# A change to a kernel

A Trainium2 kernel in raw Bass. Each change is traced through the code before it is run; then its result is given, and at the end why.

## The inputs

From the reference program:

~~~python
D_MODEL = 1024
BATCH = 1
SEQ = 1024
DEPTH = 2
GRID_W = 64
CTX_LEN = 256
N_EVEN = (DEPTH + 1) // 2
N_ODD = DEPTH // 2
D_FF = -(-(8 * D_MODEL) // (3 * 256)) * 256
NORM_EPS = 1e-6
D_HY = D_MODEL // 2
HY_ORDER = 2
HY_SHORT = 3
HY_EMB = 33
HY_BANDS = (HY_EMB - 1) // 2
HY_FILTER_ORDER = 64
HY_FAST_DECAY = 0.3
HY_SLOW_DECAY = 1.5
HY_TARGET = 1e-2
MLA_HEADS = 8
MLA_NOPE = 64
MLA_ROPE = 32
MLA_V = 64
MLA_Q_RANK = 384
MLA_KV_RANK = 256
MLA_SCALE = (MLA_NOPE + MLA_ROPE) ** -0.5
ROPE_AXIS = MLA_ROPE // 2
ROPE_BASE = 10000.0
Q_BLOCK = 128
EVEN_IN = (HY_ORDER + 1) * D_HY + MLA_Q_RANK + MLA_KV_RANK + MLA_ROPE
EVEN_MIX = D_HY + MLA_HEADS * MLA_V
D_RNN = 1280
RG_BLOCKS = 10
RG_BW = D_RNN // RG_BLOCKS
RG_CONV = 4
RG_C = 8.0
kernel_name = 'hybrid_hyena_mla_rglru_flow_block'
~~~

The reference program's inputs, by name, type and shape:

~~~text
x: float32 [1, 1024, 1024]
c: float32 [1, 1024]
ctx: float32 [1, 256, 1024]
c_ctx: float32 [1024]
ada_w: float32 [2, 1024, 6144]
ada_b: float32 [2, 6144]
norm1_g: float32 [2, 1024]
norm2_g: float32 [2, 1024]
ffn_w_in: float32 [2, 1024, 5632]
ffn_w_out: float32 [2, 2816, 1024]
ev_w_in: float32 [1, 1024, 2208]
hy_short_w: float32 [1, 3, 1536]
hy_short_b: float32 [1, 1536]
hy_w1: float32 [1, 33, 64]
hy_b1: float32 [1, 64]
hy_w2: float32 [1, 64, 64]
hy_b2: float32 [1, 64]
hy_w3: float32 [1, 64, 1024]
hy_freq: float32 [1, 64]
hy_bias: float32 [1, 2, 512]
mla_q_norm_g: float32 [1, 384]
mla_w_uq: float32 [1, 384, 768]
mla_kv_norm_g: float32 [1, 256]
mla_w_ukv: float32 [1, 256, 1024]
mla_qk_g_q: float32 [1, 96]
mla_qk_g_k: float32 [1, 96]
ev_w_out: float32 [1, 1024, 1024]
rg_w_in: float32 [1, 1024, 2560]
rg_conv_w: float32 [1, 4, 1280]
rg_conv_b: float32 [1, 1280]
rg_w_a: float32 [1, 2, 10, 128, 128]
rg_b_a: float32 [1, 2, 1280]
rg_w_x: float32 [1, 2, 10, 128, 128]
rg_b_x: float32 [1, 2, 1280]
rg_lambda: float32 [1, 2, 1280]
rg_w_out: float32 [1, 1280, 1024]
~~~

## The kernel

This version passes the check below. Parts that the changes do not touch are left out, as marked.

~~~python
import math
from contextlib import ExitStack, contextmanager
import numpy as np
import concourse.bass as bass
from concourse import mybir
F32 = mybir.dt.float32
F32R = mybir.dt.float32r
ACT = mybir.ActivationFunctionType
ALU = mybir.AluOpType
AX_X = mybir.AxisListType.X
P = 128
D = 1024
KT = D // P
LAT, CTX = 1024, 256
T = LAT + CTX
NT = T // P
# ... lines 17 to 23 left out
Q_RANK, KV_RANK, ROPE = 384, 256, 32
NOPE, VD, HEADS = 64, 64, 8
QD = NOPE + ROPE
LT = (Q_RANK + KV_RANK) // P
MLA_SCALE = QD ** -0.5
D_RNN = 1280
RT = D_RNN // P
HID_F = 64
EMB = 33
GRID_W = 64
BANK = 512
CHUNKS = {T: [(0, 512), (512, 512), (1024, 256)], LAT: [(0, 512), (512, 512)]}
N_LAT, R_LAT, M_LAT = 1536, 12, 8
N_CTX, R_CTX, M_CTX = 384, 3, 2
ORDER_LAT = [0, 6, 1, 2, 3, 4, 5]
ORDER_CTX = [0, 4]
# ... lines 40 to 52 left out
SS0 = 2000
WS = KT * P
W0 = SS0 + T
S0 = W0 + 2 * WS
X0 = S0 + 4 * WS
H0 = X0 + KT * T
R0 = H0 + 2 * KT * T
END = (229368 - BASE) // 32 * 8
ATT0 = END - 4 * T
CONSTS = {}
_at = C0
for _name, _len in (("ident", P), ("ones", P), ("mods", 2 * 96), ("coef", 4 * 32), ("gains", 4 * KT), ("ada_b", 2 * 48),
                    ("hy_w", 12 * 3), ("hy_b", 12), ("hy_bias", 8), ("mlp", 3), ("cc", 16), ("silu_c", 16),
                    ("g_lat", 5), ("rg_w", 40), ("rg_b", 10), ("rg_ba", 40), ("rg_lam", 20), ("rg_sp", 80),
# ... lines 67 to 73 stand in the diff
FFN_PAIRS = GROUPS * 3
PHASES = [Phase("ev_in", 9, 9), Phase("ev_out", 4, 4), Phase("ffn0", FFN_PAIRS, GROUPS * 6),
          Phase("rg_in", RT, 3 * RT), Phase("rg_out", KT, KT // 2), Phase("ffn1", FFN_PAIRS, GROUPS * 6)]
PH = {}
_w = _a = 0
for _p in PHASES:
# ... lines 80 to 84 left out
class Steps:
    def __init__(self, eng, sem):
        self.eng, self.sem, self.n, self.extra = eng, sem, 0, 0
# ... lines 88 to 96 left out
        before = self.n
# ... lines 98 to 102 left out
class Kernel:
    def __init__(self, nc, ctx, dram):
        self.nc, self.ctx, self.d, self.placed = nc, ctx, dram, {}
        self.bank = ctx.enter_context(nc.psum_tensor("bank", [P, 8, BANK], F32))
        self.acc = [self.bank[:, 3 * s:3 * s + 3, :].rearrange("p b n -> p (b n)") for s in range(2)]
        self.w = [self.at(f"w_raw{s}", W0 + s * WS, [P, WS]) for s in range(2)]
        self.w_hi = [self.at(f"w_hi{s}", S0 + 2 * s * WS, [P, WS], F32R) for s in range(2)]
        self.w_lo = [self.at(f"w_lo{s}", S0 + (2 * s + 1) * WS, [P, WS], F32R) for s in range(2)]
        self.x = self.at("x", X0, [P, KT, T])
        self.h_hi = self.at("h_hi", H0, [P, KT, T], F32R)
        self.h_lo = self.at("h_lo", H0 + KT * T, [P, KT, T], F32R)
        self.ss = self.at("ss", SS0, [P, T])
        self.c = c = {name: self.at("c_" + name, at, [P, n]) for name, (at, n) in CONSTS.items()}
        self.ident, self.ones, self.mods, self.coef = c["ident"], c["ones"], c["mods"], c["coef"]
        self.gains, self.ada_b, self.cc, self.silu_c = c["gains"], c["ada_b"], c["cc"], c["silu_c"]
        self.hy_w, self.hy_b, self.hy_bias, self.mlp = c["hy_w"], c["hy_b"], c["hy_bias"], c["mlp"]
        self.g_lat, self.stat, self.rstd = c["g_lat"], c["stat"], c["rstd"]
        self.rg_w, self.rg_b, self.rg_ba = c["rg_w"], c["rg_b"], c["rg_ba"]
        self.rg_lam, self.rg_sp = c["rg_lam"], c["rg_sp"]
        self.w_full = [self.sem(f"weights_landed{s}") for s in range(2)]
        self.split_hi = [self.sem(f"weights_hi{s}") for s in range(2)]
        self.split_lo = [self.sem(f"weights_lo{s}") for s in range(2)]
        self.half_done, self.hi_ready, self.h_mid = self.sem("half_done"), self.sem("hi_ready"), self.sem("h_mid")
        self.acc_full = [self.sem(f"sums_ready{s}") for s in range(2)]
        self.acc_free = [self.sem(f"sums_read{s}") for s in range(2)]
        self.stat_full, self.ms_ready, self.sd_ready = self.sem("stat_full"), self.sem("ms_ready"), self.sem("sd_ready")
        self.diag_ready, self.bc_full, self.rr_ready = self.sem("diag_ready"), self.sem("bc_full"), self.sem("rr_ready")
        self.xr_ready, self.h_ready = self.sem("xr_ready"), self.sem("h_ready")
        self.x_new, self.sq_ready, self.ss_done = self.sem("x_new"), self.sem("sq_ready"), self.sem("ss_done")
        self.sqs = 0
    def at(self, name, word, shape, dt=F32):
        key = (word, tuple(shape), str(dt))
        if key not in self.placed:
            self.placed[key] = self.nc.alloc_sbuf_tensor_at(name, shape, dt, offset=BASE + 4 * word)
        return self.placed[key]
    def sem(self, name):
        return self.ctx.enter_context(self.nc.semaphore(name))
# ... lines 140 to 151 left out
def split_hi(k, e, s, pair, sem, count):
    e.wait_ge(k.w_full[s], pair * 16 + 16)
    e.wait_ge(sem, count)
    e.activation(k.w_hi[s][:, :], k.w[s][:, :], ACT.Copy).then_inc(k.split_hi[s], 1)
# ... lines 156 to 159 left out
def product(k, e, s, out, kt, rhs, tokens, at=0, stride=P, first=True, last=True, ready=None, base=0):
    for kk in range(kt):
# ... lines 162 to 165 left out
        passes = ((k.w_hi[s], hi), (k.w_hi[s], lo), (k.w_lo[s], hi))
        for n, (w, x) in enumerate(passes):
            for c, m in CHUNKS[tokens]:
                mm = e.matmul(out[:, c:c + m], w[:, c1:c1 + P], x[:, c:c + m],
                              start=(first and kk == 0 and n == 0), stop=(last and kk == kt - 1 and n == 2))
    return mm
def item(k, e, s, pair, use, rhs, tokens, ready=None, base=0):
    e.wait_ge(k.split_lo[s], pair + 1)
    e.wait_ge(k.acc_free[s], use + 1)
    product(k, e, s, k.acc[s], KT, rhs, tokens, ready=ready, base=base).then_inc(k.acc_full[s], 1)
NORM_TILES = [NT, NT, NT, LAT // P]
class Norm:
    def __init__(self, k, n):
        self.n, self.tiles = n, NORM_TILES[n]
        self.tokens = self.tiles * P
        self.chunks = CHUNKS[self.tokens]
        self.diag = k.at(f"diag{n}", R0, [P, T])
        self.rr = k.at(f"rr{n}", R0 + T, [P, T])
        self.xr = k.at(f"xr{n}", R0 + 2 * T, [P, 2, T])
        self.diags = sum(NORM_TILES[:n])
        self.bcs = sum(len(CHUNKS[t * P]) for t in NORM_TILES[:n])
        self.h_base = n * KT
    def tensor(self, k, e):
        if k.sqs:
            e.wait_ge(k.ss_done, k.sqs)
        for j in range(self.tiles):
            mm = e.matmul(k.bank[:, 6, j:j + 1], k.ss[:, j * P:(j + 1) * P], k.ones[:, 0:1], start=True, stop=True)
        mm.then_inc(k.stat_full, 1)
# ... lines 194 to 199 left out
    def vector(self, k, e, steps):
        t = self.tiles
        e.wait_ge(k.stat_full, self.n + 1)
        e.tensor_scalar(k.stat[:, 0:t], k.bank[:, 6, 0:t], 1.0 / D, EPS, ALU.mult, ALU.add).then_inc(k.ms_ready, 1)
# ... lines 204 to 208 left out
        e.wait_ge(k.rr_ready, self.bcs + len(self.chunks))
        def low(kk):
            e.wait_ge(k.hi_ready, self.h_base + kk + 1)
            e.tensor_tensor(k.h_lo[:, kk, 0:self.tokens], self.xr[:, kk % 2, 0:self.tokens],
                            k.h_hi[:, kk, 0:self.tokens].bitcast(F32), ALU.subtract).then_inc(k.h_ready, 1)
        for kk in range(KT):
# ... lines 215 to 221 left out
    def scalar(self, k, e):
# ... lines 223 to 228 left out
        for kk in range(KT):
            e.wait_ge(k.xr_ready, self.h_base + kk + 1)
            for who, (c0, c1) in enumerate(((0, LAT), (LAT, T))[:1 + (self.tokens > LAT)]):
                at = (n * 2 + who) * 2 * KT + kk
                half = self.xr[:, kk % 2, c0:c1]
# ... lines 234 to 240 left out
class Stream:
    def __init__(self, k):
        words = KT * ADA_M * P
        assert H0 + 30080 + ADA_M * P <= END - words and words <= 4 * WS
        self.w = [k.at(f"ada_w{s}", at, [P, KT, ADA_M * P]) for s, at in enumerate((S0, END - words))]
        self.full = [k.sem(f"ada_landed{s}") for s in range(2)]
        self.sums = [k.sem(f"ada_sums{s}") for s in range(2)]
        self.read = [k.sem(f"ada_read{s}") for s in range(2)]
        self.stored = [k.sem(f"ada_stored{s}") for s in range(2)]
        self.columns = [k.sem(f"ada_columns{s}") for s in range(2)]
        self.row = [k.at(f"ada_row{s}", H0 + 28544 + s * ADA_M * P, [P, ADA_M * P]) for s in range(2)]
        self.out = [k.bank[0:2, 4 + s, 0:ADA_M * P] for s in range(2)]
        self.turned = [k.bank[:, 4 + s, ADA_M * P:ADA_M * (P + 2)] for s in range(2)]
        self.made = self.copied = 0
# ... lines 255 to 261 left out
    def products(self, k, e, count):
        with e.Fori(0, count) as n:
            i = n + self.made
            for s in range(2):
                e.wait_ge(self.full[s], i * 16 + 16)
                e.wait_ge(self.stored[s], i + 1)
                for kk in range(KT):
                    mm = e.matmul(self.out[s], k.silu_c[:, 2 * kk:2 * kk + 2], self.w[s][:, kk, :],
                                  start=(kk == 0), stop=(kk == KT - 1))
                mm.then_inc(self.sums[s], 1)
            for s in range(2):
                e.wait_ge(self.read[s], i + 1)
                for m in range(ADA_M):
                    tr = e.matmul(self.turned[s][:, 2 * m:2 * m + 2], self.row[s][0:2, m * P:(m + 1) * P],
# ... lines 276 to 289 left out
    def coefficients(self, k, e, steps):
# ... lines 291 to 293 left out
        bias = k.ada_b[:, :].unsqueeze(2).to_broadcast([P, 96, 2])
        steps(e.tensor_tensor(mods, mods, bias, ALU.add))
        for n in range(4):
            gain = k.gains[:, n * KT:(n + 1) * KT]
            for who in range(2):
                shift = mods[:, 24 * n:24 * n + 8, who]
                scale = mods[:, 24 * n + 8:24 * n + 16, who]
# ... lines 301 to 304 left out
def butterfly_lat(e, steps, x, y, t):
# ... lines 306 to 311 left out
    def scale(o, a, c, lag=0):
# ... lines 313 to 345 left out
SPREAD_LAT = {0: (0,), 6: (1,), 1: (2, 3), 2: (4, 5), 3: (6, 7), 4: (8, 9), 5: (10, 11)}
SPREAD_CTX = {0: (0,), 4: (2, 3)}
# ... lines 348 to 366 left out
def prologue(k):
# ... lines 368 to 392 left out
    landed, w3_landed, mm_full, arg_ready = k.sem("f_landed"), k.sem("f_w3_landed"), k.sem("f_sums"), k.sem("f_arg")
# ... lines 394 to 398 left out
    before = [sum(npos[p] for p, _ in jobs[:j]) for j in range(5)]
    with nc.Block() as block:
# ... lines 401 to 419 left out
        def _(e):
# ... lines 421 to 424 left out
            for c, n in CHUNKS[T]:
                mm = e.matmul(k.acc[0][0:HID_F, c:c + n], w12[0:EMB, 0:HID_F], zin[0:EMB, c:c + n], start=True, stop=True)
# ... lines 427 to 430 left out
            for c, n in CHUNKS[T]:
                mm = e.matmul(k.acc[0][0:HID_F, c:c + n], w12[0:HID_F, HID_F:2 * HID_F], tmp[0:HID_F, c:c + n],
# ... lines 433 to 436 left out
            for order in range(2):
# ... lines 438 to 446 left out
                for j in (2 * order, 2 * order + 1):
                    part = jobs[j][0]
                    e.wait_ge(xh_ready, j + 1)
                    residues, spread = (ORDER_LAT, SPREAD_LAT) if part == "lat" else (ORDER_CTX, SPREAD_CTX)
# ... lines 451 to 460 left out
        def _(e):
# ... lines 462 to 483 left out
            for order in range(2):
                for t in range(NT):
                    g = order * NT + t
                    e.wait_ge(tile_full, g + 1)
                    e.tensor_tensor(hw[:, t, :], k.bank[:, 6 + g % 2, :], win[:, t, :], ALU.mult).then_inc(hw_ready, 1)
                e.wait_ge(hw_ready, (order + 1) * NT)
# ... lines 490 to 496 left out
                e.sem_inc(xh_ready, 1)
                e.wait_ge(spec_full, before[j + 1])
                butterfly_ctx(e, steps, hw[:, M_LAT:NT], xh)
                e.sem_inc(xh_ready, 1)
# ... lines 501 to 503 left out
        def _(e):
# ... lines 505 to 508 left out
            e.activation(sp[:, 20:40], sp[:, 0:20], ACT.Exp, scale=-1.0).then_inc(acts, 1)
# ... lines 510 to 519 left out
            for j, (part, order) in enumerate(jobs):
# ... lines 521 to 524 left out
                for pos in range(npos[part]):
# ... lines 526 to 528 left out
                    e.activation(spec[:, 2 * pos:2 * pos + 2, :], k.bank[:, b:b + 2, :], ACT.Copy).then_inc(spec_read, 1)
# ... lines 530 to 536 left out
        def _(e):
            for s in range(2):
                e.sem_inc(ada.stored[s], 1)
# ... lines 540 to 546 left out
def even_in(k):
# ... lines 548 to 557 left out
    with nc.Block() as block:
# ... lines 559 to 568 left out
        def _(e):
            norm.scalar(k, e)
            split_hi(k, e, 0, w0, k.acc_full[0], 1)
            with e.Fori(0, HP) as i:
                for s in range(2):
# ... lines 574 to 576 left out
                    e.activation(uc[:, s, :], k.acc[s][:, 0:T], ACT.Identity, scale=taps[:, i * 2 + s, 1:2],
                                 bias=k.hy_b[:, bass.ds(i * 2 + s, 1)]).then_inc(centre, 1)
            for j in range(LT + 1):
# ... lines 580 to 583 left out
                if j < LT:
                    e.activation(lat[:, j, :], k.acc[s][:, 0:T], ACT.Copy).then_inc(k.acc_free[s], 1)
                else:
                    e.activation(rope[0:ROPE, :], k.acc[s][0:ROPE, 0:T], ACT.Copy).then_inc(k.acc_free[s], 1)
        @block.vector
        def _(e):
# ... lines 590 to 592 left out
            with steps.loop(HP, 6) as i:
                for s in range(2):
# ... lines 595 to 608 left out
                    e.sem_inc(done, 1)
# ... lines 610 to 612 left out
        def _(e):
            e.sem_inc(uc_free, 2)
            with e.Fori(0, HP) as i:
                for s in range(2):
# ... lines 617 to 619 left out
                    e.sem_inc(uc_free, 1)
def rotate(e, steps, x, out, cos, sin, t1, heads):
    shape = [P, heads, ROPE]
    steps(e.tensor_tensor(t1, x, cos.unsqueeze(1).to_broadcast(shape), ALU.mult))
    halves = lambda a: a.rearrange("p h (g c) -> p h g c", g=2)
    sb = halves(sin.unsqueeze(1).to_broadcast(shape))
    xv, ov = halves(x), halves(out)
    return t1, xv, sb
def latents(k):
    nc, d = k.nc, k.d
    lat = k.at("lat", R0, [P, LT, T])
# ... lines 631 to 642 stand in the diff
    at = R0 + 8000
    assert at + 5056 <= END
    qb = k.at("qb", at, [P, 2, HEADS, QD])
    kb = k.at("kb", at + 1536, [P, 2, HEADS, QD])
    sqq = k.at("sqq", at + 3072, [P, HEADS, QD])
    sqk = k.at("sqk", at + 3840, [P, HEADS, NOPE])
    sqr = k.at("sqr", at + 4352, [P, ROPE])
    krow = k.at("krow", at + 4384, [P, 1, ROPE])
    kout = k.at("kout", at + 4416, [P, 1, ROPE])
    st = k.at("st", at + 4448, [P, 8])
    ss = k.at("hs", at + 4456, [P, 32])
    rcur = k.at("rcur", at + 4488, [P, 2, P])
    t1 = k.at("rot1", S0 + 2560, [P, HEADS, ROPE])
    t2 = k.at("rot2", S0 + 2816, [P, HEADS, ROPE])
    landed, folded = k.sem("m_landed"), k.sem("m_folded")
    cur, sq_ready = [k.sem(f"m_cur{s}") for s in range(2)], k.sem("m_sq")
    sums, tr_full = k.sem("m_sums"), k.sem("m_tr")
    ms, sd, hsq, hss, hsd, vout, tok = (k.sem("m_" + n) for n in ("ms", "sd", "hsq", "hss", "hsd", "v", "tok"))
    freed = [k.sem(f"m_freed{s}") for s in range(2)]
    steps_sem = k.sem("m_steps")
    HH = HEADS // 2
    qps = lambda s: k.bank[:, 4 * s:4 * s + 2, 0:HH * QD].rearrange("p b (h c) -> p b h c", c=QD)
    kvps = lambda s: k.bank[:, 4 * s + 2:4 * s + 4, :].rearrange("p b (h c) -> p b h c", c=NOPE + VD)
    two = lambda a: a.rearrange("p (b h) c -> p b h c", b=2)
# ... lines 667 to 679 stand in the diff
                    e.tensor_copy(lcur[:, s, :, :], lat[:, :, bass.ds(i * 256 + s * P, P)]).then_inc(cur[s], 1)
                    e.tensor_copy(rcur[0:ROPE, s, :], rope[0:ROPE, bass.ds(i * 256 + s * P, P)]).then_inc(cur[s], 1)
        @block.tensor
        def _(e):
            e.wait_ge(folded, 5)
            with e.Fori(0, NT // 2) as i:
                for s in range(2):
                    e.wait_ge(freed[s], i * 2 + 2)
                    e.wait_ge(cur[s], i * 2 + 2)
                    for half in range(2):
                        for kk in range(3):
                            e.matmul(k.bank[:, 4 * s + half, 0:HH * QD], lcur[:, s, kk, :],
# ... lines 692 to 698 stand in the diff
                        c = 384 if kk < 3 else 386
                        mm = e.matmul(k.bank[:, 4 * s, c:c + 1], sqc[:, s, kk, :], k.ones[:, 0:1],
                                      start=kk in (0, 3), stop=kk in (2, 4))
                    mm.then_inc(sums, 1)
                for s in range(2):
                    e.wait_ge(tok, i * 2 + (s + 1))
                    e.wait_ge(vout, i * 2 + (s + 1))
                    for h in range(HEADS):
                        e.transpose(k.bank[0:QD, 4 * s + h // 4, (h % 4) * P:(h % 4 + 1) * P], qb[:, s, h, :], k.ident[:, :])
                    for h in range(HEADS):
                        mm = e.transpose(k.bank[0:QD, 4 * s + 2 + h // 4, (h % 4) * P:(h % 4 + 1) * P], kb[:, s, h, :],
                                         k.ident[:, :])
                    mm.then_inc(tr_full, 1)
        @block.scalar
        def _(e):
            with e.Fori(0, NT // 2) as i:
                for s in range(2):
                    e.wait_ge(cur[s], i * 2 + 2)
                    e.activation(sqc[:, s, :, :], lcur[:, s, :, :], ACT.Square).then_inc(sq_ready, 1)
                for s in range(2):
                    e.wait_ge(ms, i * 2 + (s + 1))
                    e.activation(st[:, 2:4], st[:, 0:2], ACT.Sqrt).then_inc(sd, 1)
                    e.wait_ge(hss, i * 4 + (2 * s + 1))
# ... lines 722 to 729 stand in the diff
                    e.wait_ge(tr_full, i * 2 + (s + 1))
                    e.activation(qT[0:QD, :, bass.ds(i * 256 + s * P, P)].rearrange("p (b h) c -> p b h c", b=2),
                                 k.bank[0:QD, 4 * s:4 * s + 2, :].rearrange("p b (h c) -> p b h c", c=P),
                                 ACT.Copy).then_inc(freed[s], 1)
        @block.vector
        def _(e):
# ... lines 736 to 746 stand in the diff
                    e.wait_ge(sums, i * 2 + (s + 1))
                    steps(e.tensor_scalar(st[:, 0:1], k.bank[:, 4 * s, 384:385], 1.0 / Q_RANK, EPS, ALU.mult, ALU.add))
                    e.tensor_scalar(st[:, 1:2], k.bank[:, 4 * s, 386:387], 1.0 / KV_RANK, EPS, ALU.mult, ALU.add).then_inc(ms, 1)
                    e.wait_ge(sd, i * 2 + (s + 1))
                    e.reciprocal(st[:, 4:6], st[:, 2:4]).then_inc(hss, 1)
                    e.wait_ge(hsq, i * 6 + (3 * s + 3))
                    e.wait_ge(hss, i * 4 + (2 * s + 1))
                    steps(e.tensor_reduce(ss[:, 0:8], sqq[:, :, 0:NOPE], AX_X, ALU.add), 1)
                    steps(e.tensor_reduce(ss[:, 8:16], sqk[:, :, :], AX_X, ALU.add), 2)
                    steps(e.tensor_reduce(ss[:, 16:24], sqq[:, :, NOPE:QD], AX_X, ALU.add), 3)
                    steps(e.tensor_reduce(ss[:, 24:25], sqr[:, :], AX_X, ALU.add), 2)
                    steps(e.tensor_scalar(ss[:, 0:16], ss[:, 0:16], 1.0 / NOPE, EPS, ALU.mult, ALU.add), 1)
                    e.tensor_scalar(ss[:, 16:25], ss[:, 16:25], 1.0 / ROPE, EPS, ALU.mult, ALU.add).then_inc(hss, 1)
# ... lines 760 to 773 left out
                    for x, out, tmp1, tmp2, n in ((q[:, :, NOPE:QD], q[:, :, NOPE:QD], t1[:, :, :], t2[:, :, :], HEADS),
# ... lines 775 to 778 left out
                        for a in range(2):
                            pick = lambda y, b: y.rearrange("p h (g c) -> p h g c", g=2)[:, :, :, 8 * b:8 * b + 8]
                            si = sin[:, tile, :].rearrange("p (g c) -> p g c", g=2)[:, :, 8 * a:8 * a + 8]
                            steps(e.tensor_tensor(pick(tmp2, a), pick(x, 1 - a),
                                                  si.unsqueeze(1).to_broadcast([P, n, 2, 8]), ALU.mult), 2 - 2 * a)
                        steps(e.tensor_tensor(out, tmp1, tmp2, ALU.add))
                    e.tensor_copy(kk_[:, :, NOPE:QD], kout[:, :, :].to_broadcast([P, HEADS, ROPE])).then_inc(tok, 1)
                for s in range(2):
                    e.wait_ge(tr_full, i * 2 + (s + 1))
                    e.tensor_copy(kT[0:QD, :, bass.ds(i * 256 + s * P, P)].rearrange("p (b h) c -> p b h c", b=2),
                                  k.bank[0:QD, 4 * s + 2:4 * s + 4, :].rearrange("p b (h c) -> p b h c", c=P)
                                  ).then_inc(freed[s], 1)
def attention(k):
# ... lines 792 to 938 stand in the diff
    xh = [k.at(f"h_xh{h}", at + h * 14 * CH, [P, 14, CH]) for h in range(2)]
    yr = [k.at(f"h_yr{h}", at + h * 14 * CH, [P, 2, 1536]) for h in range(2)]
    ys = [k.at(f"h_ys{h}", at + 7168 + h * 14 * CH, [P, 14, CH]) for h in range(2)]
    spec = k.at("h_spec", at + 14336, [P, 14, D_HY])
    gate = k.at("h_gate", at + 21504, [P, CT, T])
    zt = [k.at(f"h_zt{h}", at + 26624 + h * M_LAT * CH, [P, M_LAT, CH]) for h in range(2)]
    cv = [k.at(f"h_cv{h}", at + 26624 + h * M_LAT * CH, [P, 2, LAT]) for h in range(2)]
    z = k.at("h_z", R0, [P, CT, T])
    ti = k.at("h_ti", R0 + 5120, [P, TAB])
    assert R0 + 5120 + TAB <= ATT0 and at + 30720 == R0
    tf = k.at("h_tf", S0, [P, TAB])
# ... lines 950 to 952 left out
    landed, spec_in, gate_in = k.sem("y_landed"), k.sem("y_spec_in"), k.sem("y_gate_in")
# ... lines 954 to 957 left out
    spread = {"lat": SPREAD_LAT, "ctx": SPREAD_CTX}
# ... lines 959 to 967 left out
    sums = lambda h: k.bank[:, 4 * h:4 * h + 3, :].rearrange("p b n -> p (b n)")
    with nc.Block() as block:
        @block.sync
        def _(e):
            e.dma_start(z[:, :, :], d["u"][0:CT].rearrange("m p t -> p m t")).then_inc(landed, 16)
            e.dma_start(tf[:, :], d["tab_f"]).then_inc(landed, 16)
            e.dma_start(ti[:, :], d["tab_i"]).then_inc(landed, 16)
# ... lines 975 to 984 left out
        def _(e):
            e.wait_ge(landed, 48)
            for pair in pairs:
                for j, part, order, h in pair:
# ... lines 989 to 991 left out
                    for m in range(blocks[part]):
                        for c in range(2):
                            tok = tok0[part] + m * P
                            tr = e.transpose(k.bank[:, 4 * h + m // 2, m % 2 * CH + c * P:m % 2 * CH + (c + 1) * P],
                                             z[:, 2 * h + c, tok:tok + P], k.ident[:, :])
                        if m % 2:
                            tr.then_inc(zt_full, 1)
# ... lines 999 to 1006 left out
                for j, part, order, h in pair:
                    e.wait_ge(sp_read, pb[j + 1])
                    for c in range(2):
# ... lines 1010 to 1012 left out
                        for pos, r in enumerate(resid[part]):
                            o = yo[part][r]
                            mm = inverse(e, ti, ys[h], r, pos, c, out[:, o:o + (P if r in (0, 6) else 2 * P)])
                        mm.then_inc(yr_full, 1)
        @block.scalar
        def _(e):
            for pair in pairs:
                for j, part, order, h in pair:
                    for m in range(0, blocks[part], 2):
                        e.wait_ge(zt_full, (zb[j] + m) // 2 + 1)
                        e.activation(zt[h][:, m:m + 2, :].rearrange("p m c -> p (m c)"), k.bank[:, 4 * h + m // 2, :],
                                     ACT.Copy).then_inc(zt_read, 1)
                for j, part, order, h in pair:
                    for c in range(2):
                        e.wait_ge(yr_full, 2 * j + c + 1)
                        e.activation(yr[h][:, c, 0:width[part]], sums(h)[:, 0:width[part]], ACT.Copy).then_inc(yr_read, 1)
# ... lines 1029 to 1146 left out
def even_out(k):
# ... lines 1148 to 1152 left out
    attT = k.at("attT", ATT0, [P, 4, T])
# ... lines 1154 to 1193 left out
def ffn(k, layer):
# ... lines 1195 to 1208 left out
    half = KT // 2
# ... lines 1210 to 1304 left out
def rg_lru(k):
# ... lines 1306 to 1319 left out
    bias = k.rg_ba[:, :].rearrange("p (n g) -> p n g", g=4)
    exp_scale = k.rg_sp[:, 0:20].rearrange("p (n g) -> p n g", g=2)
    tanh_scale = k.rg_sp[:, 60:80].rearrange("p (n g) -> p n g", g=2)
    with nc.Block() as block:
# ... lines 1324 to 1334 left out
        def _(e):
            norm.tensor(k, e)
            with e.Fori(0, RT) as i:
# ... lines 1338 to 1341 left out
                for g in range(4):
                    s = g % 2
                    e.wait_ge(k.acc_free[s], i * 3 + (a0 + 2 + g // 2))
                    for c, n in CHUNKS[T]:
                        mm = e.matmul(k.acc[s][:, c:c + n], gw[:, g, :], xc[:, c:c + n], start=True, stop=True)
# ... lines 1347 to 1453 left out
    half = RT // 2
# ... lines 1455 to 1527 left out
    return tuple(np.concatenate(x, axis=1).astype(np.float32) for x in (fwd, inv))
# ... lines 1529 to 1531 left out
        kk = np.arange(length, dtype=np.float32)
# ... lines 1533 to 1536 left out
        half = length // 2
# ... lines 1538 to 1540 left out
    return (np.ascontiguousarray(np.concatenate(zs, axis=1), dtype=np.float32),
            np.ascontiguousarray(np.concatenate(wins, axis=1), dtype=np.float32))
def _rope_tables():
    row = np.repeat(np.arange(LAT // GRID_W, dtype=np.float32), GRID_W)
    col = np.tile(np.arange(GRID_W, dtype=np.float32), LAT // GRID_W)
    inv = (np.float32(10000.0) ** (-np.arange(0, 16, 2, dtype=np.float32) / np.float32(16))).astype(np.float32)
    cos, sin = np.ones((T, ROPE), np.float32), np.zeros((T, ROPE), np.float32)
# ... lines 1548 to 1555 left out
    kk, mm = w.shape
# ... lines 1557 to 1579 left out
    ri = a["rg_w_in"][0].reshape(KT, P, 2, RT, P)
    ri = ri[:, :, ::-1].transpose(3, 2, 1, 0, 4).reshape(RT, 2, P, WS)
# ... lines 1582 to 1610 left out
def build(nc, arrays):
    dram = {n: nc.dram_tensor("in_" + n, v.shape, mybir.dt.from_np(v.dtype), kind="ExternalInput").ap()
            for n, v in arrays.items()}
    dram["u"] = nc.dram_tensor("u_scratch", (12, P, T), F32, kind="Internal").ap()
    dram["x_kept"] = nc.dram_tensor("x_kept", (P, KT, LAT), F32, kind="Internal").ap()
    dram["spec_lat"] = nc.dram_tensor("spec_lat", (2, P, 14, D_HY), F32, kind="Internal").ap()
    dram["spec_ctx"] = nc.dram_tensor("spec_ctx", (2, P, 4, D_HY), F32, kind="Internal").ap()
    dram["out"] = nc.dram_tensor("out_0", (P, KT, LAT), F32, kind="ExternalOutput").ap()
# ... lines 1619 to 1628 left out
~~~

## The check

Each version is built for the chip and then run in the instruction-level simulator with its race detector on. The run must end, and the outputs must be finite and agree with the reference within bounds. A version can fail by a data race, a semaphore race, a deadlock, NaN or inf, wrong values, a read of memory that it has not written, or a refusal by the build. The simulator fills memory that was never written with NaN and refuses most reads of bytes that still belong to an earlier tile.

## Change 1, to the kernel above

~~~diff
--- before.py
+++ after.py
@@ -67,7 +67,10 @@
                     ("stat", 16), ("rstd", 16)):
     CONSTS[_name] = (_at, _len)
     _at += -(-_len // 8) * 8
-assert _at <= SS0
+assert _at + 320 <= SS0
+COS0 = _at
+V0 = X0 + 20480
+WQ0 = V0 + NT * 4 * 192
 class Phase:
     def __init__(self, name, pairs, uses):
         self.name, self.pairs, self.uses = name, pairs, uses
@@ -631,12 +634,13 @@
     rope = k.at("rope", R0 + 6400, [P, T])
     kT = k.at("kT", X0, [P, HEADS, T])
     qT = k.at("qT", X0 + 10240, [P, HEADS, T])
-    v = k.at("v", X0 + 20480, [P, NT, HEADS * VD])
-    wq = k.at("wq", X0 + 25600, [P, 3, HEADS * QD])
-    wkv = k.at("wkv", X0 + 27904, [P, 2, 1024])
-    gq = k.at("gq", X0 + 29952, [P, QD])
-    gk = k.at("gk", X0 + 30048, [P, QD])
-    cos = k.at("cos", X0 + 30144, [P, NT, ROPE])
+    v = k.at("v", V0, [P, NT, 4, 3, VD])
+    wq = k.at("wq", WQ0, [P, 3, HEADS * QD])
+    wkv = [k.at(f"wkv{n}", at, [P, 1024]) for n, at in enumerate((S0 + 3072, SS0))]
+    gq = k.at("gq", WQ0 + 2304, [P, QD])
+    gk = k.at("gk", WQ0 + 2400, [P, QD])
+    assert WQ0 + 2496 <= R0
+    cos = k.at("cos", COS0, [P, NT, ROPE])
     sin = k.at("sin", R0 + 7680, [P, NT, ROPE])
     lcur = k.at("lcur", S0, [P, 2, LT, P])
     sqc = k.at("sqc", S0 + 1280, [P, 2, LT, P])
@@ -667,13 +671,16 @@
     with nc.Block() as block:
         @block.sync
         def _(e):
-            for t, name in ((wq, "w_uq"), (wkv, "w_ukv"), (cos, "cos"), (sin, "sin")):
+            for t, name in ((wq, "w_uq"), (cos, "cos"), (sin, "sin")):
                 e.dma_start(t[:, :, :], d[name]).then_inc(landed, 16)
+            for kk in range(2):
+                e.dma_start(wkv[kk][:, :], d["w_ukv"][:, kk, :]).then_inc(landed, 16)
             e.dma_start(gq[:, :], d["gq"]).then_inc(landed, 16)
             e.dma_start(gk[:, :], d["gk"]).then_inc(landed, 16)
-            e.wait_ge(landed, 96)
+            e.wait_ge(landed, 112)
         @block.gpsimd
         def _(e):
+            e.memset(v[:, :, :, 1, :], 1.0)
             with e.Fori(0, NT // 2) as i:
                 for s in range(2):
                     e.wait_ge(freed[s], i * 2 + 2)
@@ -692,7 +699,7 @@
                                      wq[:, kk, half * HH * QD:(half + 1) * HH * QD], start=(kk == 0), stop=(kk == 2))
                         for kk in range(2):
                             e.matmul(k.bank[:, 4 * s + 2 + half, :], lcur[:, s, 3 + kk, :],
-                                     wkv[:, kk, half * 512:(half + 1) * 512], start=(kk == 0), stop=(kk == 1))
+                                     wkv[kk][:, half * 512:(half + 1) * 512], start=(kk == 0), stop=(kk == 1))
                     e.transpose(k.bank[:, 4 * s + 1, 384:384 + ROPE], rcur[0:ROPE, s, :], k.ident[0:ROPE, 0:ROPE])
                     e.wait_ge(sq_ready, i * 2 + (s + 1))
                     for kk in range(LT):
@@ -722,8 +729,9 @@
                     e.activation(two(sqq[:, :, :]), qps(s), ACT.Square, scale=st[:, 4:5]).then_inc(hsq, 1)
                     e.activation(two(sqk[:, :, :]), kvps(s)[:, :, :, 0:NOPE], ACT.Square, scale=st[:, 5:6]).then_inc(hsq, 1)
                     e.activation(sqr[:, :], k.bank[:, 4 * s + 1, 384:384 + ROPE], ACT.Square).then_inc(hsq, 1)
-                    e.activation(v[:, i * 2 + s, :].rearrange("p (b h c) -> p b h c", b=2, c=VD), kvps(s)[:, :, :, NOPE:],
-                                 ACT.Copy, scale=st[:, 5:6]).then_inc(vout, 1)
+                    heads = k.bank[:, 4 * s + 2:4 * s + 4, :].rearrange("p b (h e c) -> p (b h) e c", e=2, c=NOPE + VD)
+                    e.activation(v[:, i * 2 + s, :, ::2, :], heads[:, :, :, NOPE:], ACT.Copy, scale=st[:, 5:6]
+                                 ).then_inc(vout, 1)
                     e.wait_ge(hss, i * 4 + (2 * s + 2))
                     e.activation(ss[:, 0:25], ss[:, 0:25], ACT.Sqrt).then_inc(hsd, 1)
                 for s in range(2):
@@ -736,11 +744,11 @@
             for s in range(2):
                 e.sem_inc(freed[s], 2)
             steps = Steps(e, steps_sem)
-            e.wait_ge(landed, 96)
+            e.wait_ge(landed, 112)
             for kk in range(3):
                 e.tensor_scalar(wq[:, kk, :], wq[:, kk, :], k.g_lat[:, kk:kk + 1], None, ALU.mult).then_inc(folded, 1)
             for kk in range(2):
-                e.tensor_scalar(wkv[:, kk, :], wkv[:, kk, :], k.g_lat[:, 3 + kk:4 + kk], None, ALU.mult).then_inc(folded, 1)
+                e.tensor_scalar(wkv[kk][:, :], wkv[kk][:, :], k.g_lat[:, 3 + kk:4 + kk], None, ALU.mult).then_inc(folded, 1)
             with steps.loop(NT // 2, 48) as i:
                 for s in range(2):
                     q, kk_, kr = qb[:, s, :, :], kb[:, s, :, :], k.bank[:, 4 * s + 1, 384:384 + ROPE]
@@ -792,147 +800,179 @@
     nc = k.nc
     kT = k.at("kT", X0, [P, HEADS, T])
     qT = k.at("qT", X0 + 10240, [P, HEADS, T])
-    v = k.at("v", X0 + 20480, [P, NT, HEADS * VD])
-    att = k.at("att_tok", X0 + 25600, [P, NT, HEADS * VD])
-    assert X0 + 30720 == R0 and R0 + 7712 <= ATT0
-    p = k.at("probs", R0, [P, 2, T])
-    pT = k.at("probsT", R0 + 2560, [P, 2, NT, P])
-    qcur = k.at("qcur", R0 + 5120, [P, 2, T])
-    mx = k.at("mx", R0 + 7680, [P, 2])
-    ng = k.at("ng", R0 + 7688, [P, 2])
-    rs = k.at("rs", R0 + 7696, [P, 2])
-    ri = k.at("ri", R0 + 7704, [P, 2])
+    v = k.at("v", V0, [P, NT, 4, 3, VD])
+    at = WQ0
+    k_hi, k_lo, q_hi, q_lo = ([k.at(f"a_{name}{n}", at + (4 * n + m) * T, [P, T], F32R) for n in range(2)]
+                              for m, name in enumerate(("khi", "klo", "qhi", "qlo")))
+    assert at + 8 * T <= ATT0
+    pT = k.at("probsT", S0, [P, 4, BANK])
+    ri = k.at("a_ri", S0 + 4 * BANK, [P, 2, BANK])
+    mx = k.at("a_mx", S0 + 6 * BANK, [P, 2, 16])
     attT = k.at("attT", ATT0, [P, 4, T])
-    q_ready, s_full, mx_ready, p_ready = k.sem("a_q"), k.sem("a_scores"), k.sem("a_max"), k.sem("a_p")
-    t_full, t_read, pv_full, pv_out = k.sem("a_t"), k.sem("a_t_read"), k.sem("a_pv"), k.sem("a_out")
-    max_made, inverse_ready = k.sem("a_max_made"), k.sem("a_inverse")
-    aT_full, aT_read = k.sem("a_aT"), k.sem("a_aT_read")
-    N = 2 * NT
-    TURNS = HEADS // 2
-    kinds = [(hp, j, NT, 0) if j < LAT // P else (hp, j, CTX // P, LAT) for hp in range(2) for j in range(NT)]
-    groups = lambda keys: [(g, min(4, keys - g)) for g in range(0, keys, 4)]
-    G = [sum(len(groups(kind[2])) for kind in kinds[:n]) for n in range(N + 1)]
-    assert N % 2 == 0 and G[N] % 2 == 0
-    class Turn:
-        def __init__(self, i):
-            self.i = i
-        def kind(self, n):
-            return kinds[n % N]
-        def head(self, n):
-            return self.i * 2 + (kinds[n % N][0] + 2 * (n // N))
-        def step(self, n):
-            return self.i * N + n
-        def group(self, n):
-            return self.i * G[N] + (G[n % N] + n // N * G[N])
-    def turns(e, body):
-        with e.Fori(0, TURNS - 1) as i:
-            body(Turn(i), False)
-        body(Turn(TURNS - 1), True)
-    flat = lambda n: k.acc[n % 2]
+    hi_ready, lo_ready, edges = k.sem("a_hi"), k.sem("a_lo"), k.sem("a_edges")
+    s_full, mx_done, slot_full, slot_read = k.sem("a_scores"), k.sem("a_max"), k.sem("a_slot"), k.sem("a_slot_read")
+    pv_done, ri_ready, att_done = (k.sem("a_" + n) for n in ("pv", "ri", "att"))
+    KEYS = [(kt, 0, 512, 0) for kt in range(NT)] + [(kt, 512, 512, 1) for kt in range(NT)]
+    KEYS += [(kt, LAT, CTX, 2) for kt in (8, 9)]
+    UNITS = len(KEYS)
+    LAST = {9: 0, 19: 1, 21: 2}
+    MAX_AT = [3, 4, 5, 7, 8, 12, 13, 15, 16, 17]
+    SPREAD_AT = [6, 9, 14, 17, 20]
+    EARLY, AHEAD = 4, 3
+    total = HEADS * UNITS
+    ROWS = (1, 3, 4)
+    unit_slot, row_slot = {}, {}
+    def next_slot():
+        return len(unit_slot) + len(row_slot)
+    for p in range(2):
+        row_slot[0, p] = next_slot()
+    for u in range(AHEAD):
+        unit_slot[u] = next_slot()
+    for u in range(total):
+        if u + AHEAD < total:
+            unit_slot[u + AHEAD] = next_slot()
+        if 1 <= u <= 3:
+            row_slot[0, u + 1] = next_slot()
+        if u // UNITS + 1 < HEADS and u % UNITS in SPREAD_AT:
+            row_slot[u // UNITS + 1, SPREAD_AT.index(u % UNITS)] = next_slot()
+    slot_bank = lambda n: 3 + n % 3
     with nc.Block() as block:
         @block.gpsimd
         def _(e):
-            for h in range(2):
-                e.tensor_copy(qcur[0:QD, h, :], qT[0:QD, h, :]).then_inc(q_ready, 1)
-            with e.Fori(0, TURNS - 1) as i:
-                for hp in range(2):
-                    e.wait_ge(s_full, i * N + (hp * NT + NT))
-                    e.tensor_copy(qcur[0:QD, hp, :], qT[0:QD, i * 2 + (hp + 2), :]).then_inc(q_ready, 1)
+            for n in range(2):
+                e.memset(k_hi[n][96:97, :].bitcast(F32), 1.0).then_inc(edges, 1)
+                e.memset(k_lo[n][96:97, :].bitcast(F32), 0.0).then_inc(edges, 1)
+                e.memset(q_lo[n][96:97, :].bitcast(F32), 0.0).then_inc(edges, 1)
+            for h in range(HEADS):
+                if h >= 2:
+                    e.wait_ge(slot_full, unit_slot[(h - 1) * UNITS - 1] + 1)
+                e.tensor_copy(k_hi[h % 2][0:QD, :], kT[0:QD, h, :]).then_inc(hi_ready, 1)
+                e.tensor_copy(q_hi[h % 2][0:QD, :], qT[0:QD, h, :]).then_inc(hi_ready, 1)
         @block.tensor
         def _(e):
-            e.sem_inc(pv_out, 2)
-            e.sem_inc(t_read, 2)
-            def scores(t, n, chunks):
-                hp, j, keys, k0 = t.kind(n)
-                if j == 0 and chunks[0] == 0:
-                    e.wait_ge(q_ready, t.head(n) + 1)
-                for c in chunks:
-                    m = min(BANK, keys * P - c * BANK)
-                    if m <= 0:
-                        continue
-                    mm = e.matmul(k.bank[:, 3 * (n % 2) + c, 0:m], qcur[0:QD, hp, j * P:(j + 1) * P],
-                                  kT[0:QD, t.head(n), k0 + c * BANK:k0 + c * BANK + m], start=True, stop=True)
-                    if c == (keys * P - 1) // BANK:
-                        mm.then_inc(s_full, 1)
-            def body(t, ends):
-                for n in range(N):
-                    hp, j, keys, k0 = t.kind(n)
-                    ahead = n + 2 < N or not ends
-                    e.wait_ge(p_ready, t.step(n) + 1)
-                    for g, (g0, m) in enumerate(groups(keys)):
-                        e.wait_ge(t_read, t.group(n) + (g + 1))
-                        if g < 2:
-                            e.wait_ge(pv_out, t.step(n) + (g + 1))
-                        for kt in range(g0, g0 + m):
-                            tr = e.transpose(k.bank[:, 6 + (G[n] + g) % 2, (kt - g0) * P:(kt - g0 + 1) * P],
-                                             p[:, n % 2, kt * P:(kt + 1) * P], k.ident[:, :])
-                        tr.then_inc(t_full, 1)
-                        if ahead:
-                            scores(t, n + 2, [g] if g < len(groups(keys)) - 1 else list(range(g, 3)))
-                    e.wait_ge(t_read, t.group(n) + (len(groups(keys)) + 2))
-                    for kt in range(keys):
-                        mm = e.matmul(k.bank[:, 6 + (G[n + 1] - 1) % 2, 256:256 + VD], pT[:, n % 2, kt, :],
-                                      v[:, k0 // P + kt, bass.ds(t.head(n) * VD, VD)],
-                                      start=(kt == 0), stop=(kt == keys - 1))
-                    mm.then_inc(pv_full, 1)
-            scores(Turn(0), 0, [0, 1, 2])
-            scores(Turn(0), 1, [0, 1, 2])
-            turns(e, body)
-            e.wait_ge(pv_out, 2 + N * TURNS)
-            for t in range(NT):
-                if t >= 8:
-                    e.wait_ge(aT_read, t - 7)
-                for f in range(4):
-                    tr = e.transpose(k.bank[:, t % 8, f * P:(f + 1) * P], att[:, t, f * P:(f + 1) * P], k.ident[:, :])
-                tr.then_inc(aT_full, 1)
+            def scores(h, j):
+                e.wait_ge(hi_ready, 2 * h + 2)
+                if h * NT + j:
+                    e.wait_ge(mx_done, h * NT + j)
+                q = q_hi[h % 2][0:QD, j * P:(j + 1) * P]
+                for c, m in CHUNKS[T] if j < 8 else [(LAT, CTX)]:
+                    out = c if j < 8 else 0
+                    mm = e.matmul(k.acc[0][:, out:out + m], q, k_hi[h % 2][0:QD, c:c + m], start=True, stop=True)
+                mm.then_inc(s_full, 1)
+            def spread(h, p):
+                e.wait_ge(mx_done, h * NT + 2 * p + 2)
+                slot = row_slot[h, p]
+                if slot >= 3:
+                    e.wait_ge(slot_read, slot - 2)
+                for n in range(2):
+                    j = 2 * p + n
+                    mm = e.matmul(k.bank[:, slot_bank(slot), n * P:(n + 1) * P], mx[:, h % 2, j:j + 1].to_broadcast([P, P]),
+                                  k.ident[:, :], start=True, stop=True)
+                mm.then_inc(slot_full, 1)
+            def transposed(u):
+                h, (kt, q0, m, c) = u // UNITS, KEYS[u % UNITS]
+                e.wait_ge(lo_ready, 2 * h + 2)
+                slot = unit_slot[u]
+                e.wait_ge(slot_read, max(row_slot[h, ROWS[c]] + 1, slot - 2))
+                n = h % 2
+                passes = ((k_hi, q_hi), (k_hi, q_lo), (k_lo, q_hi))
+                for i, (a, b) in enumerate(passes):
+                    mm = e.matmul(k.bank[:, slot_bank(slot), 0:m], a[n][0:QD + 1, kt * P:(kt + 1) * P], b[n][0:QD + 1, q0:q0 + m],
+                                  start=(i == 0), stop=(i == 2))
+                mm.then_inc(slot_full, 1)
+            def values(u):
+                h, (kt, q0, m, c) = u // UNITS, KEYS[u % UNITS]
+                chunk, first = 3 * h + c, u % UNITS in (0, 10, 20)
+                if first and chunk >= 2:
+                    e.wait_ge(att_done, chunk - 1)
+                e.wait_ge(slot_read, unit_slot[u] + 1)
+                both = v[:, kt, h // 2, h % 2:h % 2 + 2, :].rearrange("p a c -> p (a c)")
+                e.matmul(k.bank[:, 6 + chunk % 2, 0:m], both, pT[:, u % 4, 0:m], start=first, stop=u % UNITS in LAST
+                         ).then_inc(pv_done, 1)
+            e.wait_ge(edges, 6)
+            for j in range(EARLY):
+                scores(0, j)
+            spread(0, 0)
+            spread(0, 1)
+            for u in range(AHEAD):
+                transposed(u)
+            for u in range(total):
+                h, at = u // UNITS, u % UNITS
+                if u + AHEAD < total:
+                    transposed(u + AHEAD)
+                if u < 3:
+                    for j in (EARLY + 2 * u, EARLY + 2 * u + 1):
+                        scores(0, j)
+                if 1 <= u <= 3:
+                    spread(0, u + 1)
+                if h + 1 < HEADS and at in MAX_AT:
+                    scores(h + 1, MAX_AT.index(at))
+                if h + 1 < HEADS and at in SPREAD_AT:
+                    spread(h + 1, SPREAD_AT.index(at))
+                values(u)
         @block.vector
         def _(e):
-            def maximum(t, n):
-                keys = t.kind(n)[2]
-                e.wait_ge(s_full, t.step(n) + 1)
-                e.reduce_max(mx[:, n % 2:n % 2 + 1], flat(n)[:, 0:keys * P], AX_X).then_inc(max_made, 1)
-                e.wait_ge(max_made, t.step(n) + 1)
-                e.tensor_scalar(ng[:, n % 2:n % 2 + 1], mx[:, n % 2:n % 2 + 1], -MLA_SCALE, None,
-                                ALU.mult).then_inc(mx_ready, 1)
-            def body(t, ends):
-                for n in range(N):
-                    hp, j, keys, k0 = t.kind(n)
-                    if n + 2 < N or not ends:
-                        maximum(t, n + 2)
-                    e.wait_ge(p_ready, t.step(n) + 1)
-                    e.reciprocal(ri[:, n % 2:n % 2 + 1], rs[:, n % 2:n % 2 + 1]).then_inc(inverse_ready, 1)
-                    e.wait_ge(inverse_ready, t.step(n) + 3)
-                    e.wait_ge(pv_full, t.step(n) + 1)
-                    e.tensor_scalar(att[:, j, bass.ds(t.head(n) * VD, VD)], k.bank[:, 6 + (G[n + 1] - 1) % 2, 256:256 + VD],
-                                    ri[:, n % 2:n % 2 + 1], None, ALU.mult).then_inc(pv_out, 1)
-            e.sem_inc(inverse_ready, 2)
-            maximum(Turn(0), 0)
-            maximum(Turn(0), 1)
-            turns(e, body)
+            def low(h):
+                e.wait_ge(hi_ready, 2 * h + 1)
+                e.tensor_tensor(k_lo[h % 2][0:QD, :], kT[0:QD, h, :], k_hi[h % 2][0:QD, :].bitcast(F32), ALU.subtract
+                                ).then_inc(lo_ready, 1)
+                e.wait_ge(hi_ready, 2 * h + 2)
+                e.tensor_tensor(q_lo[h % 2][0:QD, :], qT[0:QD, h, :], q_hi[h % 2][0:QD, :].bitcast(F32), ALU.subtract
+                                ).then_inc(lo_ready, 1)
+            def maximum(h, j):
+                e.wait_ge(s_full, h * NT + j + 1)
+                e.reduce_max(mx[:, h % 2, j:j + 1], k.acc[0][:, 0:T if j < 8 else CTX], AX_X).then_inc(mx_done, 1)
+            def normalise(u):
+                h, (kt, q0, m, c) = u // UNITS, KEYS[u % UNITS]
+                chunk = 3 * h + c
+                own = slice(64 * (h % 2), 64 * (h % 2) + 64)
+                sums = slice(64 - 64 * (h % 2), 128 - 64 * (h % 2))
+                out = k.bank[:, 6 + chunk % 2, 0:m]
+                e.wait_ge(pv_done, u + 1)
+                e.reciprocal(ri[own, chunk % 2, 0:m], out[sums]).then_inc(ri_ready, 1)
+                e.wait_ge(ri_ready, chunk + 1)
+                e.tensor_tensor(attT[own, h // 2, q0:q0 + m], out[own], ri[own, chunk % 2, 0:m], ALU.mult
+                                ).then_inc(att_done, 1)
+            low(0)
+            for j in range(NT):
+                maximum(0, j)
+            for h in range(HEADS):
+                if h + 1 < HEADS:
+                    low(h + 1)
+                    for j in range(5):
+                        maximum(h + 1, j)
+                normalise(h * UNITS + 9)
+                if h + 1 < HEADS:
+                    for j in range(5, NT):
+                        maximum(h + 1, j)
+                normalise(h * UNITS + 19)
+                normalise(h * UNITS + 21)
         @block.scalar
         def _(e):
-            def exps(t, n):
-                keys = t.kind(n)[2]
-                e.wait_ge(mx_ready, t.step(n) + 1)
-                e.wait_ge(inverse_ready, t.step(n) + 1)
-                e.activation(p[:, n % 2, 0:keys * P], flat(n)[:, 0:keys * P], ACT.Exp, bias=ng[:, n % 2:n % 2 + 1],
-                             scale=MLA_SCALE, accum_out=rs[:, n % 2:n % 2 + 1]).then_inc(p_ready, 1)
-            def body(t, ends):
-                for n in range(N):
-                    keys = t.kind(n)[2]
-                    if n + 1 < N or not ends:
-                        exps(t, n + 1)
-                    e.wait_ge(pv_out, t.step(n) + 1)
-                    for g, (g0, m) in enumerate(groups(keys)):
-                        e.wait_ge(t_full, t.group(n) + (g + 1))
-                        e.activation(pT[:, n % 2, g0:g0 + m, :].rearrange("p a b -> p (a b)"),
-                                     k.bank[:, 6 + (G[n] + g) % 2, 0:m * P], ACT.Copy).then_inc(t_read, 1)
-            exps(Turn(0), 0)
-            turns(e, body)
-            for t in range(NT):
-                e.wait_ge(aT_full, t + 1)
-                e.activation(attT[:, :, t * P:(t + 1) * P], k.bank[:, t % 8, :].rearrange("p (f c) -> p f c", c=P),
-                             ACT.Copy).then_inc(aT_read, 1)
+            def row(h, p):
+                slot = row_slot[h, p]
+                e.wait_ge(slot_full, slot + 1)
+                e.activation(q_hi[h % 2][96:97, 256 * p:256 * (p + 1)], k.bank[96:97, slot_bank(slot), 0:256], ACT.Copy,
+                             scale=-1.0).then_inc(slot_read, 1)
+            def exps(u):
+                slot, m = unit_slot[u], KEYS[u % UNITS][2]
+                e.wait_ge(slot_full, slot + 1)
+                if u >= 4:
+                    e.wait_ge(pv_done, u - 3)
+                e.activation(pT[:, u % 4, 0:m], k.bank[:, slot_bank(slot), 0:m], ACT.Exp, scale=MLA_SCALE
+                             ).then_inc(slot_read, 1)
+            row(0, 0)
+            row(0, 1)
+            for u in range(AHEAD):
+                exps(u)
+            for u in range(total):
+                h, at = u // UNITS, u % UNITS
+                if u + AHEAD < total:
+                    exps(u + AHEAD)
+                if 1 <= u <= 3:
+                    row(0, u + 1)
+                if h + 1 < HEADS and at in SPREAD_AT:
+                    row(h + 1, SPREAD_AT.index(at))
 def hyena(k):
     nc, d = k.nc, k.d
     at, CH = X0, D_HY // 2
~~~

### Trace

1. The diff, hunk by hunk.
- Constants: reserves 320 words (`COS0`) and defines `V0 = X0 + 20480` and `WQ0 = V0 + 7680`.
- `latents` tiles: `v` becomes [P,10,4,3,64], `wq`/`gq`/`gk` move to `WQ0`, `wkv` splits into two tiles at `S0 + 3072` and `SS0`, and `cos` moves.
- `latents` sync and gpsimd: seven DMAs, count 112, and a memset of ones.
- `latents` tensor, scalar, vector: indexing of `wkv` and `v`.
- `attention`: rewritten with F32R hi/lo copies plus row 96, scores on banks 0-2, slots on banks 3-5, value sums on banks 6-7, and ten semaphores.

2. Layout, in words: W0=3280, S0=5328, X0=9424, H0=19664, R0=40144. V0=29904 and WQ0=37584. `gk` ends at 37584+2496=40080, below R0. The attention copies end at 37584+10240=47824. The old passing assert had R0+7712=47856 <= ATT0, so the new one holds. `v` ends exactly at WQ0. Constants are 1048 words with padding; with `cos` that is 1368 plus C0, against 2000. C0 is in left-out lines, so the assert closes only if C0 <= 632.

3. Can the moved `latents` tiles hit live ones? `sqc` ends at S0+2560, `rot1` at S0+2816 and `rot2` at S0+3072. `wkv0` fills S0+3072..4096 and stops at X0. `wkv1` fills 2000..3024, inside `ss`, before W0=3280. The visible reader of `ss` is `norm.tensor`; its writers are left out. It would matter only if a later norm used a sum left there across `latents`. `k.sqs` and `ss_done` show sums made anew.

4. Loads: `wq`, `cos`, `sin` make 48, two `wkv` 80, `gq` and `gk` 112. Both waits say 112, the full total, so no partial count can satisfy them. Vector then folds 3+2=5 tiles, and tensor waits `folded, 5`.

5. Who writes `v`? Two banks as `(b h) e c` give stride 256 for the merged four, since two h steps make 512, one bank. Pair j, e is head 2j+e. It goes to slots 0 and 2 through `::2`, shape [P,4,2,64] on both sides. The memset fills slot 1 of all 40 pairs. Do these writes race? Their bytes are disjoint, and `v` is read only in the next block.

6. Is row 96 sound? `k_hi` row is 1, `k_lo` and `q_lo` rows are 0, `q_hi` row is -max. The three passes add -max once. Rounding of max, or taking it from the hi scores only, shifts a whole query equally and cancels in the division. Tensor waits `edges, 6`; the memsets number 2*3=6. `spread` computes sum over k of mx[k]*ident[k,n] = mx[n] on every partition, so partition 96 holds the row. The zero-step stationary operand keeps dim 0 as partitions; the Trainium skill does not say it is barred.

7. Slot order. Allocation: rows (0,0),(0,1) take 0,1; units 0,1,2 take 2,3,4; u=0: unit 3=5; u=1: unit 4=6, row 2=7; u=2: unit 5=8, row 3=9; u=3: unit 6=10, row 4=11. Tensor and scalar emit this same order. Reusing a bank needs slot-3 read, and `slot_read >= slot - 2` says exactly that. One engine makes each count.

8. Can the slots block? With no row among the last three slots, `transposed(u+3)` needs exps(u), which needs `pv_done >= u-3`, the product of u-4, already issued. A spread after it needs at most exps(u+2), hence values(u-2). At u=3, row 4 (slot 11) needs slot 8, unit 5: `pv_done >= 2`, values(1), issued. `pT[u % 4]` is covered by the same wait.

9. Scores. Early j=0..3, then pairs at u=0,1,2. Row 2 at u=1 needs 6 maxima and 8 have been scored; row 3 at u=2 needs 8; row 4 at u=3 needs 10. For head h+1: row 0 at 6 needs scores from 3,4; row 1 at 9 from 5,7; row 2 at 14 from 8,12; row 3 at 17 from 13,15; row 4 at 20 from 16,17. Unit 22, issued at u=19, needs row (1,1), made at 9. Unit 32, issued at at=7 of head 1, needs row (1,3), already made. Banks 0-2 alternate under `s_full` and `mx_done`.

10. Vector order against tensor. `normalise(h*22+9)` stands behind maxima 0..4, scored by at=8, and values(9) follows without needing it. Scores j=6 at at=13 needs max 5, which stands behind that normalise; values(9) was issued first. Chunk 3h+2 at at=20 needs chunk 3h normalised, done. Chunk 3(h+1) needs chunk 3h+1, which stands behind maxima 5..9, scored by at=17. The last head has no next-head maxima, and normalises 9, 19, 21 match `LAST`. No cycle appears.

11. Double buffers. Gpsimd for h=2 overwrites `k_hi[0]` and `q_hi[0]` after `slot_full >= unit_slot[21] + 1`. Matmuls complete in program order by the Trainium skill (TensorE page), so all head 0 scores and units are finished. `low(0)` is finished too, since units waited on `lo_ready`. `low(2)` waits `hi_ready 5` then 6, inheriting that order. For head 1 the gpsimd does not wait. Scalar writes row 96 of `q_hi[0]` for head 2 at u=28 or later, after unit 21's matmuls; gpsimd writes only partitions 0..95. `mx` for h+2 is written after `s_full` from matmuls behind head h's spreads.

12. Normalisation. Even h: stationary is [v, ones], values on partitions 0-63 and sums on 64-127. Odd h: [ones, v], the reverse. `own` and `sums` agree. The reciprocal reads PSUM at 64 and writes SBUF at 0, or the reverse, both quadrant starts. The multiply has one PSUM input and one SBUF input, both on `own`, so the PSUM page's one-PSUM-input rule holds. It waits `ri_ready, chunk + 1`. Does `ri[chunk % 2]` get overwritten early? Chunk c+2's `pv_done` follows tensor's `att_done >= c+1`, closing it. Tensor meanwhile writes the other of banks 6 and 7. The destination `attT[64*(h%2)+c, h//2, t]` is the old feature layout.

13. Coverage and legality. Latent chunks take kt 0..9, context takes 8 and 9, and maxima use T or CTX columns alike. Each output is at most 512 fp32, one bank. Gpsimd touches only SBUF. F32R operands are written as F32R, except row 96, where 1.0 and 0.0 are stored through `bitcast(F32)`; both are exact. Whether the builder objects to that cannot be read here.

14. Forecast: no printed line gives a fault. The riskiest access is the reuse of `k_hi`/`q_hi` two heads later, closed by `e.wait_ge(slot_full, unit_slot[(h - 1) * UNITS - 1] + 1)`. What remains uncertain is the builder's view of the bitcast rows and the zero-step weights, plus the unseen C0. A pass is expected.

Verdict before the run: it passes the check (chance of passing: 81 in 100).

### Result

The version passed the check. It also gave the right result on a Trainium2 chip.

## Why change 1 passed

A near version failed with a data race:

~~~text
PsumBankConflict: PSUM bank conflict (core 0): DVE READ(bank) and the earlier PE WRITE(bank) both use PSUM bank 2, partitions 0-31, and nothing orders them: the earlier instruction is PE instruction #2081 and engine DVE is only synchronized with PE instructions through #2079.
Prior Instruction I-2212 :  PE Matmult out=[dt.float32@bank_set+1408:[[4096, 128], [1, 128]]] in=[dt.float32@c_ident_59_set:[[128, 128], [1, 128]], dt.float32@a_mx_2155_set+1:[[32, 128], [0, 128]]] start_tensor_calc=True stop_tensor_calc=True tile_size=(128, 128) tile_position=(0, 0)  update:S[a_max_spread]++1
[cut]
~~~

From that version to this one (the hunks that bear on the fault; 3 others are left out):

~~~diff
--- before.py
+++ after.py
@@ -821,5 +821,20 @@
     EARLY, AHEAD = 4, 3
     total = HEADS * UNITS
-    ROWS = (2, 4, 5)
+    ROWS = (1, 3, 4)
+    unit_slot, row_slot = {}, {}
+    def next_slot():
+        return len(unit_slot) + len(row_slot)
+    for p in range(2):
+        row_slot[0, p] = next_slot()
+    for u in range(AHEAD):
+        unit_slot[u] = next_slot()
+    for u in range(total):
+        if u + AHEAD < total:
+            unit_slot[u + AHEAD] = next_slot()
+        if 1 <= u <= 3:
+            row_slot[0, u + 1] = next_slot()
+        if u // UNITS + 1 < HEADS and u % UNITS in SPREAD_AT:
+            row_slot[u // UNITS + 1, SPREAD_AT.index(u % UNITS)] = next_slot()
+    slot_bank = lambda n: 3 + n % 3
     with nc.Block() as block:
         @block.gpsimd
@@ -847,23 +862,23 @@
             def spread(h, p):
                 e.wait_ge(mx_done, h * NT + 2 * p + 2)
-                if h * 5 + p:
-                    e.wait_ge(m_row, h * 5 + p)
+                slot = row_slot[h, p]
+                if slot >= 3:
+                    e.wait_ge(slot_read, slot - 2)
                 for n in range(2):
                     j = 2 * p + n
-                    mm = e.matmul(k.bank[:, 2, 256 + n * P:256 + (n + 1) * P], mx[:, h % 2, j:j + 1].to_broadcast([P, P]),
+                    mm = e.matmul(k.bank[:, slot_bank(slot), n * P:(n + 1) * P], mx[:, h % 2, j:j + 1].to_broadcast([P, P]),
                                   k.ident[:, :], start=True, stop=True)
-                mm.then_inc(m_full, 1)
+                mm.then_inc(slot_full, 1)
             def transposed(u):
                 h, (kt, q0, m, c) = u // UNITS, KEYS[u % UNITS]
                 e.wait_ge(lo_ready, 2 * h + 2)
-                e.wait_ge(m_row, h * 5 + ROWS[c])
-                if u >= 3:
-                    e.wait_ge(p_ready, u - 2)
+                slot = unit_slot[u]
+                e.wait_ge(slot_read, max(row_slot[h, ROWS[c]] + 1, slot - 2))
                 n = h % 2
                 passes = ((k_hi, q_hi), (k_hi, q_lo), (k_lo, q_hi))
                 for i, (a, b) in enumerate(passes):
-                    mm = e.matmul(k.bank[:, 3 + u % 3, 0:m], a[n][0:QD + 1, kt * P:(kt + 1) * P], b[n][0:QD + 1, q0:q0 + m],
+                    mm = e.matmul(k.bank[:, slot_bank(slot), 0:m], a[n][0:QD + 1, kt * P:(kt + 1) * P], b[n][0:QD + 1, q0:q0 + m],
                                   start=(i == 0), stop=(i == 2))
-                mm.then_inc(st_full, 1)
+                mm.then_inc(slot_full, 1)
             def values(u):
                 h, (kt, q0, m, c) = u // UNITS, KEYS[u % UNITS]
@@ -936,18 +951,23 @@
         def _(e):
             def row(h, p):
-                e.wait_ge(m_full, h * 5 + p + 1)
-                e.activation(q_hi[h % 2][96:97, 256 * p:256 * (p + 1)], k.bank[96:97, 2, 256:512], ACT.Copy, scale=-1.0
-                             ).then_inc(m_row, 1)
+                slot = row_slot[h, p]
+                e.wait_ge(slot_full, slot + 1)
+                e.activation(q_hi[h % 2][96:97, 256 * p:256 * (p + 1)], k.bank[96:97, slot_bank(slot), 0:256], ACT.Copy,
+                             scale=-1.0).then_inc(slot_read, 1)
             def exps(u):
-                kt, q0, m, c = KEYS[u % UNITS]
-                e.wait_ge(st_full, u + 1)
+                slot, m = unit_slot[u], KEYS[u % UNITS][2]
+                e.wait_ge(slot_full, slot + 1)
                 if u >= 4:
                     e.wait_ge(pv_done, u - 3)
-                e.activation(pT[:, u % 4, 0:m], k.bank[:, 3 + u % 3, 0:m], ACT.Exp, scale=MLA_SCALE).then_inc(p_ready, 1)
+                e.activation(pT[:, u % 4, 0:m], k.bank[:, slot_bank(slot), 0:m], ACT.Exp, scale=MLA_SCALE
+                             ).then_inc(slot_read, 1)
             row(0, 0)
             row(0, 1)
+            for u in range(AHEAD):
+                exps(u)
             for u in range(total):
                 h, at = u // UNITS, u % UNITS
-                exps(u)
+                if u + AHEAD < total:
+                    exps(u + AHEAD)
                 if 1 <= u <= 3:
                     row(0, u + 1)
~~~

Banks 0-2 are the tightest place. `scores` fills `k.acc[0]`, and for j < 8 `reduce_max` reads all T=1280 columns, reaching the first 256 of bank 2. The near version's `spread` wrote `k.bank[:, 2, 256 + n * P:...]`, other columns of that bank, waiting only on `mx_done` for its own pair and on `m_row`.

The message's write sits at +1408 = 1024+384 (n=1) and uses `a_mx` at +1, so j=1 of an even head, likely head 0. There `scores(0, 3)` is issued before `spread(0, 0)`, which waits for `mx_done` 2. The reader is likely `maximum(0, 3)`: its `s_full` wait orders it after the scores, but nothing orders it against the later spread. Disjoint columns do not help. The PSUM skill page gives bank × quadrant as the unit, and the message reports the same.

Now `k.bank[:, slot_bank(slot), n * P:(n + 1) * P]` with `3 + n % 3` keeps spreads in banks 3-5, and DVE reads none of them. Scores and maxima alternate alone on 0-2. Within 3-5, `e.wait_ge(slot_read, slot - 2)`, and the `max(...)` form in `transposed`, wait until slot-3, the bank's last user, has been read by ScalarE. That also holds where rows and units share the ring.

The trace in hindsight. The forecast was right. Steps 7 and 9 decided it: 7 recounts the slot order and the slot-3 wait, 9 states that "Banks 0-2 alternate under `s_full` and `mx_done`", which is the separation the near version lacked. Step 14 ranked the `k_hi`/`q_hi` reuse as riskiest; the near version's run shows the bank placement of `spread` was a more fragile point. The constants (1048 with padding, 1368 with `cos`), the slots up to 11, and the head rows recount correctly. Step 2 rested on the left-out C0, step 3 on left-out writers of `ss`, and steps 6 and 13 left the zero-step stationary operand and the bitcast row writes open. The result settles these: the build accepted them, and the chip run gave the right result.

To carry over. When small matmul outputs are placed in spare columns of a PSUM bank, check every other engine's reads of that whole bank, not just of those columns. If they move into a shared ring, recount the common slot order and check that each write waits for the read of the slot that last used its bank.
